# A change to a kernel

A Trainium2 kernel in raw Bass. Each change is traced through the code before it is run; then its result is given, and at the end why.

## The inputs

From the reference program:

~~~python
D_MODEL = 1024
BATCH = 1
SEQ = 1024
DEPTH = 1
DEC_BATCH = 1
DEC_SEQ = 32
PAST_LEN = 512
CHUNK = 64
NORM_EPS = 1e-6
ML_HEADS = 4
ML_HEAD_DIM = 128
ML_WIDTH = ML_HEADS * ML_HEAD_DIM
SWA_HEADS = 8
SWA_KV_HEADS = 2
SWA_GROUP = SWA_HEADS // SWA_KV_HEADS
SWA_HEAD_DIM = 64
SWA_WIDTH = SWA_HEADS * SWA_HEAD_DIM
SWA_KV_WIDTH = SWA_KV_HEADS * SWA_HEAD_DIM
WINDOW = 128
WINDOW_CHUNKS = WINDOW // CHUNK
ROPE_THETA = 500000.0
ROPE_DIM = SWA_HEAD_DIM // 4
MIX_WIDTH = ML_WIDTH + SWA_WIDTH
IN_SPLITS = (ML_WIDTH, 2 * ML_WIDTH, 3 * ML_WIDTH, 4 * ML_WIDTH, 4 * ML_WIDTH + ML_HEADS, 4 * ML_WIDTH + 2 * ML_HEADS, 4 * ML_WIDTH + 2 * ML_HEADS + SWA_WIDTH, 4 * ML_WIDTH + 2 * ML_HEADS + SWA_WIDTH + SWA_KV_WIDTH)
IN_COLS = 4 * ML_WIDTH + 2 * ML_HEADS + SWA_WIDTH + 2 * SWA_KV_WIDTH
PEER_HEADS = 8
N_KEYS = 128
N_EXPERTS = N_KEYS * N_KEYS
PEER_TOPK = 16
PEER_KEY_DIM = 256
PEER_HALF = PEER_KEY_DIM // 2
PEER_BLOCK = 128
~~~

The reference program's inputs, by name, type and shape:

~~~text
x_prompt: float32 [1, 1024, 1024]
x_sample: float32 [1, 32, 1024]
cache_swa_k: float32 [1, 1, 128, 2, 64]
cache_swa_v: float32 [1, 1, 128, 2, 64]
state_mlstm_c: float32 [1, 1, 4, 128, 128]
state_mlstm_n: float32 [1, 1, 4, 128]
state_mlstm_m: float32 [1, 1, 4]
norm_mix_w: float32 [1, 1024]
w_in: float32 [1, 1024, 2824]
mlstm_if_bias: float32 [1, 8]
mlstm_norm_w: float32 [1, 512]
swa_sinks: float32 [1, 8]
w_out: float32 [1, 1024, 1024]
norm_ffn_w: float32 [1, 1024]
peer_w_q: float32 [1, 1024, 2048]
peer_sub_keys_1: float32 [1, 128, 128]
peer_sub_keys_2: float32 [1, 128, 128]
peer_u: float32 [1, 16384, 1024]
peer_v: float32 [1, 16384, 1024]
norm_final_w: float32 [1024]
~~~

## The kernel

This version passes the check below. Parts that the changes do not touch are left out, as marked.

~~~python
from contextlib import ExitStack
import concourse.bass as bass
import numpy as np
from concourse import mybir
F32 = mybir.dt.float32
U32 = mybir.dt.uint32
I32 = mybir.dt.int32
ALU = mybir.AluOpType
ACT = mybir.ActivationFunctionType
AX = mybir.AxisListType
P = 128
D = 1024
DC = D // P
SEQ = 1024
DEC = 32
PAST = 512
MH, MD = 4, 128
MW = MH * MD
QH, KVH, HD = 8, 2, 64
# ... lines 20 to 24 left out
COLS = 4 * MW + 2 * MH + QH * HD + 2 * KVH * HD
# ... lines 26 to 30 left out
PH, NK, TOPK = 8, 128, 16
QC = 2 * PH
EPS = 1e-6
BIG = 1e30
LOW = -3.0e38
TILES = 1 + SEQ // P
# ... lines 37 to 46 stand in the diff
    xp_d = x_prompt.rearrange("a s d -> (a s) d")
    xs_d = x_sample.rearrange("a s d -> (a s) d")
    u_d = peer_u.rearrange("a e d -> (a e) d")
    v_d = peer_v.rearrange("a e d -> (a e) d")
    proj_d = nc.dram_tensor("proj_scratch", (TILES * P, COLS), F32, kind="Internal").ap()
    with ExitStack() as ctx:
        def sb(name, shape, dt=F32):
            return ctx.enter_context(nc.sbuf_tensor(name, shape, dt))
# ... lines 55 to 63 stand in the diff
        cat = sb("cat", [P, D])
        h2 = sb("h2", [P, D])
        reg = sb("reg", [P, 3588])
# ... lines 67 to 77 left out
        qT = pj[:, 0:2048].rearrange("p (c t) -> p c t", c=QC)
        vx = sb("vx", [P, MH, 129])
        ct = sb("ct", [P, MH, 129])
        mb = sb("mb", [P, MH])
        mrow = sb("mrow", [MH, 1])
        ktw = sb("ktw", [P, 2 * P])
        vprev = sb("vprev", [P, P])
        kprev = sb("kprev", [P, P])
        sc = sb("sc", [P, QC, NK])
        rot = sb("rot", [P, 2 * ROT])
# ... lines 88 to 94 stand in the diff
        ea = sb("ea", [P, 12])
# ... lines 96 to 98 left out
        nr = sb("nr", [P, 4])
# ... lines 100 to 107 left out
        r2 = sb("r2", [P, 2, TOPK])
        idx = sb("idx", [P, 4, TOPK], U32)
# ... lines 110 to 112 left out
        dots = sb("dots", [P, 2, TOPK])
        gl = sb("gl", [P, TOPK])
        coef = sb("coef", [P, 2, TOPK])
        diag = sb("diag", [P, NV, P])
        yo = sb("yo", [P, D])
# ... lines 118 to 124 stand in the diff
        iota_i = sb("iota_i", [P, TOPK], I32)
        iota = sb("iota", [P, TOPK])
        bias8 = sb("bias8", [P, 8])
        sink8 = sb("sink8", [P, QH])
        mnw = sb("mnw", [P, MW])
        ffw = sb("ffw", [P, D])
        fiw = sb("fiw", [P, D])
        kT = sb("kT", [P, 2, NK])
        epsc = sb("epsc", [P, 1])
        x1 = [ring[:, b, :] for b in range(2)]
# ... lines 135 to 156 stand in the diff
        qk_transposed, mqT_ready, mkT_ready = sem("qk_transposed"), sem("mqT_ready"), sem("mkT_ready")
        sums_ready, qk_ready, grow_ready = sem("sums_ready"), sem("qk_ready"), sem("grow_ready")
        gb_ready, dT_ready, exparg_ready, ex_ready = sem("gb_ready"), sem("dT_ready"), sem("exparg_ready"), sem("ex_ready")
        wT_ready, num_ready, inter_ready = sem("wT_ready"), sem("num_ready"), sem("inter_ready")
        ssq_ready, dc_ready, state_ready, mrms_ready = sem("ssq_ready"), sem("dc_ready"), sem("state_ready"), sem("mrms_ready")
        rope_ready, qr_ready, swa_transposed = sem("rope_ready"), sem("qr_ready"), sem("swa_transposed")
        sqT_ready, skT_ready, swa_scored = sem("sqT_ready"), sem("skT_ready"), sem("swa_scored")
        smarg_ready, probs_ready, probs_transposed = sem("smarg_ready"), sem("probs_ready"), sem("probs_transposed")
        pT_act, pT_dve, attn_ready, cat_ready = sem("pT_act"), sem("pT_dve"), sem("attn_ready"), sem("cat_ready")
        rows_transposed, t8_act, t8_dve = sem("rows_transposed"), sem("t8_act"), sem("t8_dve")
        mixed_ready, x2_ready, rms2_ready, h2_ready = sem("mixed_ready"), sem("x2_ready"), sem("rms2_ready"), sem("h2_ready")
        query_ready, qT_ready, keys_scored, sc_ready = sem("query_ready"), sem("qT_ready"), sem("keys_scored"), sem("sc_ready")
        topk_done, pool_step, dve_step = sem("topk_done"), sem("pool_step"), sem("dve_step")
        u_in = [sem(f"u_in{i}") for i in range(NU)]
        v_in = [sem(f"v_in{i}") for i in range(NV)]
        u_free, v_free = sem("u_free"), sem("v_free")
        dots_done, gelu_ready, coef_ready, diag_ready = sem("dots_done"), sem("gelu_ready"), sem("coef_ready"), sem("diag_ready")
        acc_set, acc_done, yrms_ready, y_ready, y_out = sem("acc_set"), sem("acc_done"), sem("yrms_ready"), sem("y_ready"), sem("y_out")
        outs_done, st_ready, st_copied, st_out = sem("outs_done"), sem("st_ready"), sem("st_copied"), sem("st_out")
        def copy_probs(eng, half, n):
            copy = eng.copy if half == 0 else eng.tensor_copy
            src = mx[:, 2 * half:2 * half + 2, :].rearrange("p b (h w t) -> p (b h) w t", h=2, w=2)
            dst = pT[:, 4 * half:4 * half + 4, :, :]
            copy(dst[:, :, 0, 0:n], src[:, :, 0, 0:n])
            copy(dst[0:n, :, 1, 0:n], src[0:n, :, 1, 0:n])
# ... lines 182 to 192 stand in the diff
                if isinstance(m, int) and m == 0:
# ... lines 194 to 229 stand in the diff
                sp.dma_start(pj[0:n, :], proj_d[bass.ds(m * P, n), :]).then_inc(p_in, 16)
                sp.dma_start(rot[0:n, :], rot_tab[bass.ds(m * P, n), :]).then_inc(p_in, 16)
            def load_x(m):
                sp.wait_ge(acc_set, m)
                sp.dma_start(xt[:, :], xp_d[bass.ds((m - 1) * P, P), :]).then_inc(x_in, 16)
            def store_y(m):
                sp.wait_ge(y_ready, m + 1)
                sp.dma_start(y[bass.ds(m * P, P), :], yo[:, :]).then_inc(y_out, 16)
            def store_state(c, n_, m_, count):
                sp.wait_ge(st_copied, count)
# ... lines 240 to 250 stand in the diff
            store_state(cs, ns, ms, 1)
# ... lines 252 to 260 left out
            sp.dma_start(vp[0, 0].rearrange("s g d -> s (g d)"), vprev[:, :]).then_inc(outs_done, 16)
# ... lines 262 to 264 left out
            sp.wait_ge(outs_done, 16 * 6)
# ... lines 266 to 279 stand in the diff
            pool.memset(wmask[0:CHUNK, :, WIN + CHUNK:], -BIG)
# ... lines 281 to 283 left out
            pool.memset(wmask[:, 0, 0:WIN], -BIG)
# ... lines 285 to 316 stand in the diff
            def rms1(m, b, n, nth):
                act.wait_ge(x1_in[b], 16 * nth)
                if not (isinstance(m, int) and m == 0):
                    act.wait_ge(h1_ready, m)
                if not (isinstance(m, int) and m < 2):
                    act.wait_ge(chunk_ready, 6 * (m - 1))
                S.activation(hT1[b][0:n, :, :].rearrange("p k t -> p (k t)"), x1[b][0:n, :], ACT.Square, accum_out=nr[0:n, 0:1])
                act.drain()
                S.activation(nr[0:n, 1:2], nr[0:n, 0:1], ACT.Sqrt, scale=1.0 / D, bias=epsc[0:n, 0:1])
# ... lines 326 to 356 stand in the diff
                S.copy(cat[0:MH, 512:640], mx[0:MH, 1, 0:P])
                act.drain().then_inc(st_copied, 1)
            def mix(s, m, n):
# ... lines 360 to 418 left out
                elif 33 <= s <= 36:
                    g = s - 33
                    act.wait_ge(query_ready, 4 * m + g + 1)
                    S.copy(qT[:, 4 * g:4 * g + 4, 0:n], mx[:, g, :].rearrange("p (c t) -> p c t", c=4)[:, :, 0:n])
# ... lines 423 to 435 stand in the diff
                    S.activation(gl[:, :], dots[:, h % 2, :], ACT.Gelu)
                    act.drain().then_inc(gelu_ready, 1)
                    for k in range(TOPK):
# ... lines 439 to 448 stand in the diff
                    act.wait_ge(y_out, 16 * m)
                S.activation(yo[:, :], acc[:, :], ACT.Square, accum_out=yr[:, 0:1])
# ... lines 451 to 457 stand in the diff
            with act.Fori(0, TILES - 2) as j:
# ... lines 459 to 462 left out
        def _(dve):
# ... lines 464 to 466 left out
            dve.wait_ge(pool_const, 1)
            dve.wait_ge(const_in, 16 * 8)
# ... lines 469 to 474 stand in the diff
                V.reciprocal(nr[0:n, 2:3], nr[0:n, 1:2])
                dve.drain()
                V.scalar_tensor_tensor(h1[b][0:n, :], x1[b][0:n, :], nr[0:n, 2:3], nmw[0:n, :], ALU.mult, ALU.mult)
# ... lines 478 to 515 stand in the diff
                    V.tensor_tensor(g8[0:n, :], pj[0:n, OFF_G:OFF_SQ], bias8[0:n, :], ALU.add)
# ... lines 517 to 519 left out
                    V.scalar_tensor_tensor(gab[0:n, 0, :], g8[0:n, 4:8], -1.0, g8[0:n, 4:8], ALU.mult, ALU.max)
# ... lines 521 to 527 stand in the diff
                    dve.drain().then_inc(mkT_ready, 1)
# ... lines 529 to 645 left out
                elif s == 29:
                    dve.wait_ge(rms2_ready, m + 1)
                    V.reciprocal(nr[0:n, 2:3], nr[0:n, 1:2])
# ... lines 649 to 655 stand in the diff
                dve.drain()
                if part == 0:
                    if m is not None:
                        dve.wait_ge(sc_ready, m + 1)
                        dve.sem_inc(dve_step, 1)
# ... lines 661 to 694 left out
                elif part == 9:
                    for a in range(2):
                        V.tensor_tensor(oh[:, a], oh[:, a], bc(i2f[:, a, :].unsqueeze(1), P, TOPK, TOPK), ALU.mult)
# ... lines 698 to 704 stand in the diff
                V.reciprocal(ez[:, 1:2], ez[:, 0:1])
                dve.drain()
                V.scalar_tensor_tensor(coef[:, h % 2, :], gl[:, :], ez[:, 1:2], ew[:, :], ALU.mult, ALU.mult)
                dve.drain().then_inc(coef_ready, 1)
            def finish(m):
# ... lines 710 to 712 left out
                V.scalar_tensor_tensor(yo[:, :], acc[:, :], yr[:, 2:3], fiw[:, :], ALU.mult, ALU.mult)
# ... lines 714 to 743 stand in the diff
            dve.wait_ge(st_out, 16 * 3)
# ... lines 745 to 748 left out
            tile(0, DEC, (1, P))
# ... lines 750 to 756 stand in the diff
            T = nc.tensor
            def transpose1(m, b, n):
                pe.wait_ge(h1_ready, m + 1)
                if not (isinstance(m, int) and m == 0):
# ... lines 761 to 804 stand in the diff
                for h in range(MH):
                    T.transpose(mx[:, 0, h * P:(h + 1) * P], ct[:, h, 0:MD], ident[:, :])
                T.transpose(mx[0:MH, 1, 0:P], ct[:, :, MD:MD + 1].rearrange("p h a -> p (h a)"), ident[:, :]).then_inc(st_ready, 1)
            def mix(s, m, n):
                if s == 1:
# ... lines 810 to 814 left out
                    for a, off in ((0, OFF_Q), (1, OFF_K)):
                        for h in range(MH):
                            last = T.transpose(mx[:, 2 + a, h * P:h * P + n], pj[0:n, off + h * MD:off + (h + 1) * MD], ident[0:n, 0:n])
# ... lines 818 to 827 stand in the diff
                    for h in range(MH):
# ... lines 829 to 853 left out
                elif s == 14:
# ... lines 855 to 857 left out
                    T.transpose(mx[:, 1, 0:n], pj[0:n, OFF_SK:OFF_SV], ident[0:n, 0:n]).then_inc(swa_transposed, 1)
# ... lines 859 to 887 left out
                elif s in (25, 26):
                    half = s - 25
                    if half == 0:
# ... lines 891 to 897 stand in the diff
                        last.then_inc(mixed_ready, 1)
                elif 32 <= s <= 35:
# ... lines 900 to 905 stand in the diff
                            last = T.matmul(mx[:, s - 32, i * P:i * P + n], wq_s[:, k, c * NK:(c + 1) * NK], t8[:, k, 0:n], start=k == 0, stop=k == DC - 1)
                    last.then_inc(query_ready, 1)
# ... lines 908 to 914 stand in the diff
                if not (isinstance(m, int) and m == 0):
                    pe.wait_ge(y_ready, m)
# ... lines 917 to 938 stand in the diff
# ... lines 939 to 970 left out
~~~

## The check

Each version is built for the chip and then run in the instruction-level simulator with its race detector on. The run must end, and the outputs must be finite and agree with the reference within bounds. A version can fail by a data race, a semaphore race, a deadlock, NaN or inf, wrong values, a read of memory that it has not written, or a refusal by the build. The simulator fills memory that was never written with NaN and refuses most reads of bytes that still belong to an earlier tile.

## Change 1, to the kernel above

~~~diff
--- before.py
+++ after.py
@@ -37,10 +37,19 @@
 NU = 4
 NV = 4
 STEPS = 39
-LAST_SLOT = 90
+EARLY = 25
 PC = [(c, min(512, COLS - c)) for c in range(0, COLS, 512)]
-def step_at(slot):
-    return [s for s in range(STEPS) if s * LAST_SLOT // STEPS == slot]
+SPREAD = {0: 16, 1: 90}
+BESIDE = [[0, 1], [2, 3], [4, 5], [6, 7, 8], [9, 10], [11, 12, 13, 14], [15, 16], [17, 18, 19], [20, 21], [22, 23], [24], []]
+def heads_of(m):
+    return PH * DEC // P if isinstance(m, int) and m == 0 else PH
+def heads_before(m):
+    return 0 if isinstance(m, int) and m == 0 else PH * m - (PH - PH * DEC // P)
+def ring_head(m, h):
+    return h if isinstance(m, int) and m == 0 else h + PH * DEC // P
+def step_at(slot, m):
+    spread = SPREAD[0 if isinstance(m, int) and m == 0 else 1]
+    return [s for s in range(STEPS) if s * spread // STEPS == slot]
 def program(nc, x_prompt, x_sample, cache_k, cache_v, st_c, st_n, st_m, norm_mix_w, w_in, if_bias, mnorm_w, sinks,
             w_out, norm_ffn_w, w_q, keys_1, keys_2, peer_u, peer_v, norm_final_w, rot_tab,
             y, kp, vp, cp, np_, mp, ks, vs, cs, ns, ms):
@@ -55,9 +64,9 @@
         def sem(name):
             return ctx.enter_context(nc.semaphore(name))
         weights = sb("weights", [P, DC * 2 * PH * NK + DC * D])
-        win_s = weights[:, 0:DC * COLS].rearrange("p (k c) -> p k c", k=DC)
-        wq_s = weights[:, 0:DC * QC * NK].rearrange("p (k c) -> p k c", k=DC)
-        wout_s = weights[:, DC * QC * NK:].rearrange("p (k c) -> p k c", k=DC)
+        win_s = [weights[:, DC * c0:DC * (c0 + w)].rearrange("p (k c) -> p k c", k=DC) for c0, w in PC]
+        wout_s = weights[:, 0:DC * D].rearrange("p (k c) -> p k c", k=DC)
+        wq_s = weights[:, DC * D:].rearrange("p (k c) -> p k c", k=DC)
         ring = sb("ring", [P, NU + NV, D])
         pj = sb("pj", [P, COLS])
         xt = sb("xt", [P, D])
@@ -88,7 +97,7 @@
         rt = reg[:, 1024:1024 + 4 * (QH + KVH) * ROT].rearrange("p (i h r) -> p i h r", i=4, r=ROT)
         g8 = sb("g8", [P, 8])
         gab = sb("gab", [P, 3, MH])
-        lf = sb("lf", [P, MH])
+        lf = sb("lf", [P, 2, MH])
         acol = sb("acol", [P, MH])
         bsum = sb("bsum", [P, 8])
         rows = sb("rows", [MH, 3, P])
@@ -118,7 +127,7 @@
         yr = sb("yr", [P, 3])
         ident = sb("ident", [P, P])
         triu = sb("triu", [P, P])
-        ntriu = sb("ntriu", [P, P])
+        rept = sb("rept", [P, P])
         dmask = sb("dmask", [P, P])
         ones = sb("ones", [P, P])
         wmask = sb("wmask", [P, 2, 2 * P])
@@ -135,22 +144,22 @@
         h1 = [ring[:, 2 + b, :] for b in range(2)]
         hT1 = [ring[:, 4 + b, :].rearrange("p (k t) -> p k t", k=DC) for b in range(2)]
         nmw = ring[:, 6, :]
-        po = [pj[:, :], reg[:, 0:COLS]]
-        r1 = nr
+        po = [(sc[:, :, :].rearrange("p c k -> p (c k)") if c < 4 else yo)[:, c % 4 * 512:c % 4 * 512 + PC[c][1]] for c in range(6)]
         mx = ctx.enter_context(nc.psum_tensor("mx", [P, 4, 512], F32))
         h2p = ctx.enter_context(nc.psum_tensor("h2p", [P, D], F32))
         acc = ctx.enter_context(nc.psum_tensor("acc", [P, D], F32))
-        pbank = [mx[:, 2, :], mx[:, 3, :], h2p[:, 0:512], h2p[:, 512:], acc[:, 0:512], acc[:, 512:]]
+        pbank = [acc[:, c % 2 * 512:c % 2 * 512 + PC[c][1]] for c in range(6)]
         bcol, blast = mx[:, 0, 0:4], mx[:, 0, 4:8]
         gcol, glast = mx[:, 0, 8:12], mx[:, 0, 12:16]
         brow, arow = mx[0:MH, 0, 16:144], mx[0:MH, 0, 144:272]
         const_in, pool_const, const_ready = sem("const_in"), sem("pool_const"), sem("const_ready")
-        win_in, x1_in = sem("win_in"), [sem("x1_in0"), sem("x1_in1")]
+        win_in, x1_in = [sem(f"win_in{c}") for c in range(6)], [sem("x1_in0"), sem("x1_in1")]
         rms1_ready, h1_ready, h1_transposed = sem("rms1_ready"), sem("h1_ready"), sem("h1_transposed")
         hT1_act, hT1_dve, chunk_ready = sem("hT1_act"), sem("hT1_dve"), sem("chunk_ready")
         chunk_act, chunk_dve = sem("chunk_act"), sem("chunk_dve")
-        proj_out, po_free = sem("proj_out"), sem("po_free")
-        w2_in, keysT_ready, keysT_done = sem("w2_in"), sem("keysT_ready"), sem("keysT_done")
+        proj_out = [sem(f"proj_out{c}") for c in range(6)]
+        wout_in, wq_in, h2p_set = sem("wout_in"), sem("wq_in"), sem("h2p_set")
+        keysT_ready = sem("keysT_ready")
         state_in, stateT_ready, state_set = sem("state_in"), sem("stateT_ready"), sem("state_set")
         p_in, x_in = sem("p_in"), sem("x_in")
         gates_ready, softplus_ready, lf_ready = sem("gates_ready"), sem("softplus_ready"), sem("lf_ready")
@@ -182,11 +191,6 @@
         block = ctx.enter_context(nc.Block())
         @block.sync
         def _(sp):
-            for dst, src in ((nmw, norm_mix_w[0]), (ffw[:, :], norm_ffn_w[0]), (fiw[:, :], norm_final_w),
-                             (mnw[:, :], mnorm_w[0]), (bias8[:, :], if_bias[0]), (sink8[:, :], sinks[0])):
-                sp.dma_start(dst, src.partition_broadcast(P)).then_inc(const_in, 16)
-            sp.dma_start(cat[:, 0:P], keys_1[0]).then_inc(const_in, 16)
-            sp.dma_start(cat[:, P:2 * P], keys_2[0]).then_inc(const_in, 16)
             def load_x1(m, b):
                 if not isinstance(m, int) or m >= 2:
                     sp.wait_ge(h1_ready, m - 1)
@@ -194,36 +198,6 @@
                     sp.dma_start(x1[b][0:DEC, :], xs_d).then_inc(x1_in[b], 16)
                 else:
                     sp.dma_start(x1[b], xp_d[bass.ds((m - 1) * P, P), :]).then_inc(x1_in[b], 16)
-            def store_proj(m, b, n):
-                sp.wait_ge(chunk_act, 3 * m + 3)
-                sp.wait_ge(chunk_dve, 3 * m + 3)
-                sp.dma_start(proj_d[bass.ds(m * P, n), :], po[b][0:n, :]).then_inc(proj_out, 16)
-                sp.wait_ge(proj_out, 16 * (m + 1))
-                sp.sem_inc(po_free, 1)
-            sp.sem_inc(po_free, 2)
-            load_x1(0, 0)
-            load_x1(1, 1)
-            for k in range(DC):
-                sp.dma_start(win_s[:, k, :], w_in[0, k * P:(k + 1) * P, :]).then_inc(win_in, 16)
-            load_x1(2, 0)
-            store_proj(0, 0, DEC)
-            with sp.Fori(0, TILES // 2 - 1) as j:
-                load_x1(2 * j + 3, 1)
-                store_proj(2 * j + 1, 1, P)
-                load_x1(2 * j + 4, 0)
-                store_proj(2 * j + 2, 0, P)
-            store_proj(TILES - 2, 1, P)
-            store_proj(TILES - 1, 0, P)
-            sp.wait_ge(chunk_ready, 6 * TILES)
-            sp.dma_start(wout_s, w_out[0].rearrange("(k p) c -> p k c", p=P)).then_inc(w2_in, 16)
-            sp.dma_start(wq_s, w_q[0].rearrange("(k p) c -> p k c", p=P)).then_inc(w2_in, 16)
-            sp.wait_ge(keysT_done, 1)
-            sp.dma_start(cat[:, 0:MW].rearrange("e (h d) -> e h d", h=MH), st_c[0, 0].rearrange("h e d -> e h d")).then_inc(state_in, 16)
-            sp.dma_start(cat[0:MH, 512:640], st_n[0, 0]).then_inc(state_in, 16)
-            sp.dma_start(cat[:, 640:768], cache_k[0, 0].rearrange("s g d -> s (g d)")).then_inc(state_in, 16)
-            sp.dma_start(vprev[:, :], cache_v[0, 0].rearrange("s g d -> s (g d)")).then_inc(state_in, 16)
-            sp.dma_start(mb[:, :], st_m[0, 0].partition_broadcast(P)).then_inc(state_in, 16)
-            sp.dma_start(mrow[:, :], st_m[0, 0].rearrange("(h a) -> h a", a=1)).then_inc(state_in, 16)
             def load_p(m, n):
                 if not (isinstance(m, int) and m == 0):
                     sp.wait_ge(keys_scored, m)
@@ -240,11 +214,57 @@
                 sp.dma_start(c[0, 0].rearrange("h e d -> e h d"), cat[:, 0:MW].rearrange("e (h d) -> e h d", h=MH)).then_inc(st_out, 16)
                 sp.dma_start(n_[0, 0], cat[0:MH, 512:640]).then_inc(st_out, 16)
                 sp.dma_start(m_[0, 0].rearrange("(h a) -> h a", a=1), mrow[:, :]).then_inc(st_out, 16)
-            load_p(0, DEC)
-            sp.wait_ge(const_ready, 1)
+            load_x1(0, 0)
+            for dst, src in ((nmw, norm_mix_w[0]), (ffw[:, :], norm_ffn_w[0]), (fiw[:, :], norm_final_w),
+                             (mnw[:, :], mnorm_w[0]), (bias8[:, :], if_bias[0]), (sink8[:, :], sinks[0])):
+                sp.dma_start(dst, src.partition_broadcast(P)).then_inc(const_in, 16)
+            sp.dma_start(h2[:, 0:P], keys_1[0]).then_inc(const_in, 16)
+            sp.dma_start(h2[:, P:2 * P], keys_2[0]).then_inc(const_in, 16)
+            for c, (c0, w) in enumerate(PC):
+                sp.dma_start(win_s[c], w_in[0, :, c0:c0 + w].rearrange("(k p) c -> p k c", p=P)).then_inc(win_in[c], 16)
+                if c == 1:
+                    load_x1(1, 1)
+            def store_proj(m, n, c):
+                sp.wait_ge(chunk_dve if c % 2 else chunk_act, 3 * m + c // 2 + 1)
+                c0, w = PC[c]
+                sp.dma_start(proj_d[bass.ds(m * P, n), c0:c0 + w], po[c][0:n, :]).then_inc(proj_out[c], 16)
+            sp.dma_start(cat[:, 0:MW].rearrange("e (h d) -> e h d", h=MH), st_c[0, 0].rearrange("h e d -> e h d")).then_inc(state_in, 16)
+            sp.dma_start(cat[0:MH, 512:640], st_n[0, 0]).then_inc(state_in, 16)
+            sp.dma_start(cat[:, 640:768], cache_k[0, 0].rearrange("s g d -> s (g d)")).then_inc(state_in, 16)
+            sp.dma_start(vprev[:, :], cache_v[0, 0].rearrange("s g d -> s (g d)")).then_inc(state_in, 16)
+            sp.dma_start(mb[:, :], st_m[0, 0].partition_broadcast(P)).then_inc(state_in, 16)
+            sp.dma_start(mrow[:, :], st_m[0, 0].rearrange("(h a) -> h a", a=1)).then_inc(state_in, 16)
+            sp.wait_ge(pool_const, 1)
             sp.dma_start(xt[0:DEC, :], xs_d).then_inc(x_in, 16)
             for old, new in ((cache_k, ks), (cache_v, vs)):
                 sp.dma_start(new[0, 0, 0:WIN - DEC], old[0, 0, DEC:WIN]).then_inc(outs_done, 16)
+            load_x1(2, 0)
+            for c in range(6):
+                store_proj(0, DEC, c)
+            for c in range(6):
+                sp.wait_ge(proj_out[c], 16)
+            load_p(0, DEC)
+            for m in (1, 2):
+                load_x1(m + 2, m % 2)
+                for c in range(6):
+                    store_proj(m, P, c)
+            with sp.Fori(0, TILES // 2 - 2) as j:
+                for i in (0, 1):
+                    load_x1(2 * j + i + 5, (i + 1) % 2)
+                    for c in range(6):
+                        store_proj(2 * j + i + 3, P, c)
+            for c in range(6):
+                store_proj(TILES - 2, P, c)
+            for c in range(6):
+                sp.wait_ge(chunk_ready, 6 * (TILES - 1) + c + 1)
+                if c == 1:
+                    sp.dma_start(wout_s, w_out[0].rearrange("(k p) c -> p k c", p=P)).then_inc(wout_in, 16)
+                elif c > 1:
+                    k = 2 * (c - 2)
+                    sp.dma_start(wq_s[:, k:k + 2, :], w_q[0, k * P:(k + 2) * P, :].rearrange("(k p) c -> p k c", p=P)).then_inc(wq_in, 16)
+                store_proj(TILES - 1, P, c)
+            for c in range(6):
+                sp.wait_ge(proj_out[c], 16 * TILES)
             sp.wait_ge(rope_ready, 1)
             sp.dma_start(ks[0, 0, WIN - DEC:WIN].rearrange("s g d -> s (g d)"), pj[0:DEC, OFF_SK:OFF_SV]).then_inc(outs_done, 16)
             sp.dma_start(vs[0, 0, WIN - DEC:WIN].rearrange("s g d -> s (g d)"), pj[0:DEC, OFF_SV:COLS]).then_inc(outs_done, 16)
@@ -266,14 +286,13 @@
             sp.wait_ge(y_out, 16 * TILES)
         @block.gpsimd
         def _(pool):
-            for t, v in ((ident, 0.0), (triu, 1.0), (ntriu, -1.0), (dmask, 0.0), (ones, 1.0), (wmask, 0.0), (sc, 0.0),
-                         (h2, 0.0), (dots, 0.0), (xt, 0.0), (ea, 0.0)):
+            for t, v in ((ident, 0.0), (triu, 1.0), (rept, 0.0), (dmask, 0.0), (ones, 1.0), (wmask, 0.0), (xt, 0.0), (ea, 0.0)):
                 pool.memset(t[:], v)
             pool.iota(iota_i[:, :], [[1, TOPK]], base=0, channel_multiplier=0)
             pool.drain()
             pool.affine_select(out=ident[:, :], in_=ident[:, :], compare_op=ALU.not_equal, fill=1.0, base=0,
                                pattern=[[-1, P]], channel_multiplier=1)
-            for t, fill in ((triu, 0.0), (ntriu, 0.0), (dmask, BIG)):
+            for t, fill in ((triu, 0.0), (dmask, BIG)):
                 pool.affine_select(out=t[:, :], in_=t[:, :], compare_op=ALU.is_ge, fill=fill, base=0,
                                    pattern=[[1, P]], channel_multiplier=-1)
             pool.drain()
@@ -285,32 +304,32 @@
             pool.drain().then_inc(pool_const, 1)
             pool.sem_inc(u_free, NU)
             pool.sem_inc(v_free, NV)
-            def gather_u(g, h, k, n):
+            def gather_u(g, h, k):
                 if k == 0:
                     pool.wait_ge(topk_done, g + 1)
                 pool.wait_ge(u_free, TOPK * g + k + 1)
                 pool.sem_inc(pool_step, 1)
-                pool.indirect_dma_start(ring[0:n, k % NU, :], None, u_d,
-                                        bass.IndirectOffsetOnAxis(ap=idx[0:n, h % 4, k:k + 1], axis=0)).then_inc(u_in[k % NU], 16)
-            def gather_v(g, h, k, n):
+                pool.indirect_dma_start(ring[:, k % NU, :], None, u_d,
+                                        bass.IndirectOffsetOnAxis(ap=idx[:, h % 4, k:k + 1], axis=0)).then_inc(u_in[k % NU], 16)
+            def gather_v(g, h, k):
                 pool.wait_ge(v_free, TOPK * g + k + 1)
                 pool.sem_inc(pool_step, 1)
-                pool.indirect_dma_start(ring[0:n, NU + k % NV, :], None, v_d,
-                                        bass.IndirectOffsetOnAxis(ap=idx[0:n, h % 4, k:k + 1], axis=0)).then_inc(v_in[k % NV], 16)
-            def tile(m, n, last):
-                for h in range(PH):
+                pool.indirect_dma_start(ring[:, NU + k % NV, :], None, v_d,
+                                        bass.IndirectOffsetOnAxis(ap=idx[:, h % 4, k:k + 1], axis=0)).then_inc(v_in[k % NV], 16)
+            def tile(m, last):
+                heads = heads_of(m)
+                for h in range(heads):
+                    g = heads_before(m) + h
                     for k in range(TOPK):
-                        if h < PH - 1:
-                            gather_u(PH * m + h + 1, h + 1, k, n)
-                        elif not last:
-                            gather_u(PH * (m + 1), 0, k, P)
-                        gather_v(PH * m + h, h, k, n)
+                        if h < heads - 1 or not last:
+                            gather_u(g + 1, ring_head(m, h + 1), k)
+                        gather_v(g, ring_head(m, h), k)
             for k in range(TOPK):
-                gather_u(0, 0, k, DEC)
-            tile(0, DEC, False)
+                gather_u(0, 0, k)
+            tile(0, False)
             with pool.Fori(0, TILES - 2) as j:
-                tile(j + 1, P, False)
-            tile(TILES - 1, P, True)
+                tile(j + 1, False)
+            tile(TILES - 1, True)
         @block.scalar
         def _(act):
             S = nc.scalar
@@ -326,31 +345,24 @@
                 act.drain().then_inc(rms1_ready, 1)
             def hT1_copy(m, b, n):
                 act.wait_ge(h1_transposed, m + 1)
-                S.copy(hT1[b][:, 0:4, 0:n], mx[:, 0, :].rearrange("p (k t) -> p k t", k=4)[:, :, 0:n])
+                S.copy(hT1[b][:, 0:4, 0:n], h2p[:, 0:512].rearrange("p (k t) -> p k t", k=4)[:, :, 0:n])
                 act.drain().then_inc(hT1_act, 1)
-            def chunk_copy(m, b, n, c):
+            def chunk_copy(m, n, c):
                 act.wait_ge(chunk_ready, 6 * m + c + 1)
-                act.wait_ge(po_free, m + 1)
-                c0, w = PC[c]
-                S.copy(po[b][0:n, c0:c0 + w], pbank[c][0:n, 0:w])
+                if not (isinstance(m, int) and m == 0):
+                    act.wait_ge(proj_out[c], 16 * m)
+                S.copy(po[c][0:n, :], pbank[c][0:n, :])
                 act.drain().then_inc(chunk_act, 1)
-            def proj_tile(m, b, n, nth, last=False):
+            def proj_tile(m, b, n, nth, beside=None, last=False):
                 if not last:
                     rms1(m + 1, 1 - b, P, nth)
-                chunk_copy(m, b, n, 0)
-                chunk_copy(m, b, n, 2)
-                if not last:
-                    hT1_copy(m + 1, 1 - b, P)
-                chunk_copy(m, b, n, 4)
-            act.wait_ge(const_ready, 1)
-            rms1(0, 0, DEC, 1)
-            hT1_copy(0, 0, DEC)
-            proj_tile(0, 0, DEC, 1)
-            with act.Fori(0, TILES // 2 - 1) as j:
-                proj_tile(2 * j + 1, 1, P, j + 2)
-                proj_tile(2 * j + 2, 0, P, j + 2)
-            proj_tile(TILES - 2, 1, P, TILES // 2 + 1)
-            proj_tile(TILES - 1, 0, P, 0, last=True)
+                for c in range(6):
+                    if c == 3 and not last:
+                        hT1_copy(m + 1, 1 - b, P)
+                    if c % 2 == 0:
+                        chunk_copy(m, n, c)
+                    for s in beside[c] if beside else ():
+                        mix(s, 0, DEC)
             def copy_state_out(count):
                 act.wait_ge(st_ready, count)
                 S.copy(cat[:, 0:MW], mx[:, 0, :])
@@ -423,13 +435,16 @@
                     act.drain().then_inc(qT_ready, 1)
                 elif s == 38:
                     act.wait_ge(keys_scored, m + 1)
-                    if not (isinstance(m, int) and m == 0):
-                        act.wait_ge(topk_done, PH * m)
-                    S.copy(sc[0:n, :, :].rearrange("p c k -> p (c k)"), mx[0:n, :, :].rearrange("p b c -> p (b c)"))
+                    if isinstance(m, int) and m == 0:
+                        S.copy(sc[:, 0:4, :].rearrange("p c k -> p (c k)"), mx[:, 0, :])
+                    else:
+                        act.wait_ge(topk_done, heads_before(m))
+                        S.copy(sc[:, :, :].rearrange("p c k -> p (c k)"), mx[:, :, :].rearrange("p b c -> p (b c)"))
                     act.drain().then_inc(sc_ready, 1)
             def tile(m, n, nxt):
-                for h in range(PH):
-                    g = PH * m + h
+                one = rept if isinstance(m, int) and m == 0 else ident
+                for h in range(heads_of(m)):
+                    g = heads_before(m) + h
                     act.wait_ge(dots_done, g + 1)
                     act.wait_ge(topk_done, g + 1)
                     S.activation(ew[:, :], top[:, h % 2, :], ACT.Exp, bias=ntop[:, h % 2:h % 2 + 1], accum_out=ez[:, 0:1])
@@ -439,10 +454,10 @@
                         if k == 0:
                             act.wait_ge(coef_ready, g + 1)
                         act.wait_ge(v_free, TOPK * g + k + 1)
-                        S.activation(diag[:, k % NV, :], ident[:, :], ACT.Copy, scale=coef[:, h % 2, k:k + 1])
+                        S.activation(diag[:, k % NV, :], one[:, :], ACT.Copy, scale=coef[:, h % 2, k:k + 1])
                         act.drain().then_inc(diag_ready, 1)
                         if nxt:
-                            for s in step_at(TOPK * h + k):
+                            for s in step_at(TOPK * h + k, m):
                                 mix(s, *nxt)
                 act.wait_ge(acc_done, m + 1)
                 if not (isinstance(m, int) and m == 0):
@@ -451,7 +466,18 @@
                 act.drain()
                 S.activation(yr[:, 1:2], yr[:, 0:1], ACT.Sqrt, scale=1.0 / D, bias=epsc[:, 0:1])
                 act.drain().then_inc(yrms_ready, 1)
-            for s in range(STEPS):
+            act.wait_ge(const_ready, 1)
+            rms1(0, 0, DEC, 1)
+            hT1_copy(0, 0, DEC)
+            proj_tile(0, 0, DEC, 1)
+            proj_tile(1, 1, P, 2, BESIDE[:6])
+            proj_tile(2, 0, P, 2, BESIDE[6:])
+            with act.Fori(0, TILES // 2 - 2) as j:
+                proj_tile(2 * j + 3, 1, P, j + 3)
+                proj_tile(2 * j + 4, 0, P, j + 3)
+            proj_tile(TILES - 2, 1, P, TILES // 2 + 1)
+            proj_tile(TILES - 1, 0, P, 0, last=True)
+            for s in range(EARLY, STEPS):
                 mix(s, 0, DEC)
             copy_state_out(1)
             tile(0, DEC, (1, P))
@@ -469,6 +495,9 @@
             V.tensor_copy(iota[:, :], iota_i[:, :])
             V.memset(vx[:, :, 128:129], 1.0)
             V.memset(epsc[:, :], EPS)
+            for q in range(P // DEC):
+                r = slice(q * DEC, (q + 1) * DEC)
+                V.tensor_copy(rept[r, 0:DEC], ident[r, r])
             dve.drain().then_inc(const_ready, 1)
             def norm1(m, b, n):
                 dve.wait_ge(rms1_ready, m + 1)
@@ -478,38 +507,32 @@
                 dve.drain().then_inc(h1_ready, 1)
             def hT1_copy(m, b, n):
                 dve.wait_ge(h1_transposed, m + 1)
-                V.tensor_copy(hT1[b][:, 4:8, 0:n], mx[:, 1, :].rearrange("p (k t) -> p k t", k=4)[:, :, 0:n])
+                V.tensor_copy(hT1[b][:, 4:8, 0:n], h2p[:, 512:].rearrange("p (k t) -> p k t", k=4)[:, :, 0:n])
                 dve.drain().then_inc(hT1_dve, 1)
-            def chunk_copy(m, b, n, c):
+            def chunk_copy(m, n, c):
                 dve.wait_ge(chunk_ready, 6 * m + c + 1)
-                dve.wait_ge(po_free, m + 1)
-                c0, w = PC[c]
-                V.tensor_copy(po[b][0:n, c0:c0 + w], pbank[c][0:n, 0:w])
+                if not (isinstance(m, int) and m == 0):
+                    dve.wait_ge(proj_out[c], 16 * m)
+                V.tensor_copy(po[c][0:n, :], pbank[c][0:n, :])
                 dve.drain().then_inc(chunk_dve, 1)
-            def proj_tile(m, b, n, last=False):
+            def proj_tile(m, b, n, beside=None, last=False):
                 if not last:
                     norm1(m + 1, 1 - b, P)
-                chunk_copy(m, b, n, 1)
-                if not last:
-                    hT1_copy(m + 1, 1 - b, P)
-                chunk_copy(m, b, n, 3)
-                chunk_copy(m, b, n, 5)
-            norm1(0, 0, DEC)
-            hT1_copy(0, 0, DEC)
-            proj_tile(0, 0, DEC)
-            with dve.Fori(0, TILES // 2 - 1) as j:
-                proj_tile(2 * j + 1, 1, P)
-                proj_tile(2 * j + 2, 0, P)
-            proj_tile(TILES - 2, 1, P)
-            proj_tile(TILES - 1, 0, P, last=True)
-            dve.wait_ge(keysT_ready, 1)
-            V.tensor_copy(kT[:, :, :].rearrange("p a k -> p (a k)"), mx[:, 0, 0:2 * NK])
-            dve.drain().then_inc(keysT_done, 1)
-            dve.wait_ge(stateT_ready, 1)
-            V.tensor_copy(ct[:, :, 0:MD], mx[:, 0, :].rearrange("p (h e) -> p h e", h=MH))
-            V.tensor_copy(ct[:, :, MD:MD + 1], mx[:, 1, 0:MH].rearrange("p (h a) -> p h a", a=1))
-            V.tensor_copy(ktw[:, 0:P], mx[:, 2, 0:P])
-            dve.drain().then_inc(state_set, 1)
+                for c in range(6):
+                    if c == 3 and not last:
+                        hT1_copy(m + 1, 1 - b, P)
+                    if c % 2:
+                        chunk_copy(m, n, c)
+                    for s in beside[c] if beside else ():
+                        mix(s, 0, DEC)
+            def set_state():
+                dve.wait_ge(keysT_ready, 1)
+                V.tensor_copy(kT[:, :, :].rearrange("p a k -> p (a k)"), mx[:, 3, 0:2 * NK])
+                dve.wait_ge(stateT_ready, 1)
+                V.tensor_copy(ct[:, :, 0:MD], mx[:, 0, :].rearrange("p (h e) -> p h e", h=MH))
+                V.tensor_copy(ct[:, :, MD:MD + 1], mx[:, 1, 0:MH].rearrange("p (h a) -> p h a", a=1))
+                V.tensor_copy(ktw[:, 0:P], mx[:, 2, 0:P])
+                dve.drain().then_inc(state_set, 1)
             def mix(s, m, n):
                 if s == 0:
                     dve.wait_ge(p_in, 32 * (m + 1))
@@ -521,7 +544,9 @@
                     dve.drain().then_inc(gates_ready, 1)
                 elif s == 2:
                     dve.wait_ge(softplus_ready, m + 1)
-                    V.scalar_tensor_tensor(lf[0:n, :], g8[0:n, 4:8], 0.0, gab[0:n, 2, :], ALU.min, ALU.subtract)
+                    V.scalar_tensor_tensor(lf[0:n, 0, :], g8[0:n, 4:8], 0.0, gab[0:n, 2, :], ALU.min, ALU.subtract)
+                    dve.drain()
+                    V.tensor_scalar(lf[0:n, 1, :], lf[0:n, 0, :], -1.0, None, ALU.mult)
                     dve.drain().then_inc(lf_ready, 1)
                     dve.wait_ge(qk_transposed, m + 1)
                     V.tensor_copy(qkT[:, 4:8, 0:n], mx[:, 3, :].rearrange("p (h t) -> p h t", h=4)[:, :, 0:n])
@@ -649,7 +674,7 @@
                     dve.drain()
                     V.scalar_tensor_tensor(h2[0:n, :], xt[0:n, :], nr[0:n, 2:3], ffw[0:n, :], ALU.mult, ALU.mult)
                     dve.drain().then_inc(h2_ready, 1)
-            def topk(g, h, part, m=None):
+            def topk(h, turn, part, m=None):
                 s1, s2 = sc[:, 2 * h, :], sc[:, 2 * h + 1, :]
                 cd = cand[:, :, :].rearrange("p a b -> p (a b)")
                 tp = top[:, h % 2, :]
@@ -698,7 +723,7 @@
                     dve.drain()
                     V.tensor_reduce(r2[:, :, :], oh[:, :, :, :], AX.X, ALU.add)
                 elif part == 10:
-                    V.scalar_tensor_tensor(idx[:, h % 4, :], r2[:, 0, :], float(NK), r2[:, 1, :], ALU.mult, ALU.add)
+                    V.scalar_tensor_tensor(idx[:, turn % 4, :], r2[:, 0, :], float(NK), r2[:, 1, :], ALU.mult, ALU.add)
                     dve.drain().then_inc(topk_done, 1)
             def weigh(g, h):
                 dve.wait_ge(gelu_ready, g + 1)
@@ -714,30 +739,48 @@
                 dve.drain().then_inc(y_ready, 1)
             def tile(m, n, nxt):
                 first = isinstance(m, int) and m == 0
-                dve.drain()
-                V.tensor_copy(h2p[:, :], h2[:, :])
-                dve.drain()
-                for h in range(PH):
-                    g = PH * m + h
+                if first:
+                    dve.wait_ge(h2p_set, 1)
+                else:
+                    dve.drain()
+                    V.tensor_copy(h2p[:, :], h2[:, :])
+                    dve.drain()
+                heads = heads_of(m)
+                for h in range(heads):
+                    g = heads_before(m) + h
                     for k in range(TOPK):
                         dve.wait_ge(u_in[k % NU], 16 * (TOPK // NU * g + k // NU + 1))
-                        V.scalar_tensor_tensor(ring[0:n, k % NU, :], ring[0:n, k % NU, :], 1.0, h2p[0:n, :], ALU.mult, ALU.mult,
-                                               accum_out=dots[0:n, h % 2, k:k + 1]).then_inc(u_free, 1)
+                        V.scalar_tensor_tensor(ring[:, k % NU, :], ring[:, k % NU, :], 1.0, h2p[:, :], ALU.mult, ALU.mult,
+                                               accum_out=dots[:, h % 2, k:k + 1]).then_inc(u_free, 1)
                         if k == TOPK - 1:
                             dve.drain().then_inc(dots_done, 1)
                         if k == 1 and not (first and h == 0):
-                            weigh(g - 1, (h - 1) % PH)
+                            weigh(g - 1, (h - 1) % 2)
                         if k == 2 and h == 1 and not first:
                             finish(m - 1)
-                        if k <= 10 and h < PH - 1:
-                            topk(g + 1, h + 1, k)
-                        elif k <= 10 and nxt:
-                            topk(g + 1, 0, k, m + 1)
+                        if k <= 10 and h < heads - 1:
+                            topk(h + 1, ring_head(m, h + 1), k)
+                        elif k <= 10 and nxt and not first:
+                            topk(0, ring_head(1, 0), k, m + 1)
                         slot = TOPK * (h - 1) + k
                         if nxt and slot >= 0:
-                            for s in step_at(slot):
+                            for s in step_at(slot, m):
                                 mix(s, *nxt)
-            for s in range(STEPS):
+                if first:
+                    for part in range(11):
+                        topk(0, ring_head(1, 0), part, 1)
+            norm1(0, 0, DEC)
+            hT1_copy(0, 0, DEC)
+            proj_tile(0, 0, DEC)
+            set_state()
+            proj_tile(1, 1, P, BESIDE[:6])
+            proj_tile(2, 0, P, BESIDE[6:])
+            with dve.Fori(0, TILES // 2 - 2) as j:
+                proj_tile(2 * j + 3, 1, P)
+                proj_tile(2 * j + 4, 0, P)
+            proj_tile(TILES - 2, 1, P)
+            proj_tile(TILES - 1, 0, P, last=True)
+            for s in range(EARLY, STEPS):
                 mix(s, 0, DEC)
             for part in range(11):
                 topk(0, 0, part, 0)
@@ -750,7 +793,7 @@
             with dve.Fori(0, TILES - 2) as j:
                 tile(j + 1, P, (j + 2, P))
             tile(TILES - 1, P, None)
-            weigh(PH * TILES - 1, PH - 1)
+            weigh(heads_before(TILES) - 1, 1)
             finish(TILES - 1)
         @block.tensor
         def _(pe):
@@ -761,44 +804,37 @@
                     pe.wait_ge(hT1_act, m)
                     pe.wait_ge(hT1_dve, m)
                 for k in range(DC):
-                    last = T.transpose(mx[:, k // 4, k % 4 * P:k % 4 * P + n], h1[b][0:n, k * P:(k + 1) * P], ident[0:n, 0:n])
+                    last = T.transpose(h2p[:, k * P:k * P + n], h1[b][0:n, k * P:(k + 1) * P], ident[0:n, 0:n])
                 last.then_inc(h1_transposed, 1)
             def project(m, b, n, c):
                 if c == 0:
                     pe.wait_ge(hT1_act, m + 1)
                     pe.wait_ge(hT1_dve, m + 1)
-                if not (isinstance(m, int) and m == 0):
-                    pe.wait_ge(chunk_dve if c % 2 else chunk_act, 3 * m - 3 + c // 2 + 1)
-                c0, w = PC[c]
+                first = isinstance(m, int) and m == 0
+                if first:
+                    pe.wait_ge(win_in[c], 16)
+                if not (first and c < 2):
+                    pe.wait_ge(chunk_dve if c % 2 else chunk_act, 3 * m + c // 2)
                 for k in range(DC):
-                    last = T.matmul(pbank[c][0:n, 0:w], hT1[b][:, k, 0:n], win_s[:, k, c0:c0 + w], start=k == 0, stop=k == DC - 1)
+                    last = T.matmul(pbank[c][0:n, :], hT1[b][:, k, 0:n], win_s[c][:, k, :], start=k == 0, stop=k == DC - 1)
                 last.then_inc(chunk_ready, 1)
-            def proj_tile(m, b, n, last=False):
-                for c in range(3):
+            def proj_tile(m, b, n, beside=None, last=False):
+                for c in range(6):
+                    if c == 3 and not last:
+                        transpose1(m + 1, 1 - b, P)
                     project(m, b, n, c)
-                if not last:
-                    transpose1(m + 1, 1 - b, P)
-                for c in range(3, 6):
-                    project(m, b, n, c)
-            pe.wait_ge(const_ready, 1)
-            transpose1(0, 0, DEC)
-            pe.wait_ge(win_in, 16 * DC)
-            proj_tile(0, 0, DEC)
-            with pe.Fori(0, TILES // 2 - 1) as j:
-                proj_tile(2 * j + 1, 1, P)
-                proj_tile(2 * j + 2, 0, P)
-            proj_tile(TILES - 2, 1, P)
-            proj_tile(TILES - 1, 0, P, last=True)
-            for a in range(2):
-                last = T.transpose(mx[:, 0, a * NK:(a + 1) * NK], cat[:, a * P:(a + 1) * P], ident[:, :])
-            last.then_inc(keysT_ready, 1)
-            pe.wait_ge(keysT_done, 1)
-            pe.wait_ge(state_in, 16 * 6)
-            for h in range(MH):
-                T.transpose(mx[:, 0, h * P:(h + 1) * P], cat[:, h * P:(h + 1) * P], ident[:, :])
-            T.transpose(mx[:, 1, 0:MH], cat[0:MH, 512:640], ident[0:MH, 0:MH])
-            T.transpose(mx[:, 2, 0:P], cat[:, 640:768], ident[:, :]).then_inc(stateT_ready, 1)
-            pe.wait_ge(state_set, 1)
+                    for s in beside[c] if beside else ():
+                        mix(s, 0, DEC)
+            def transpose_state():
+                for a in range(2):
+                    last = T.transpose(mx[:, 3, a * NK:(a + 1) * NK], h2[:, a * P:(a + 1) * P], ident[:, :])
+                last.then_inc(keysT_ready, 1)
+                pe.wait_ge(state_in, 16 * 6)
+                for h in range(MH):
+                    T.transpose(mx[:, 0, h * P:(h + 1) * P], cat[:, h * P:(h + 1) * P], ident[:, :])
+                T.transpose(mx[:, 1, 0:MH], cat[0:MH, 512:640], ident[0:MH, 0:MH])
+                T.transpose(mx[:, 2, 0:P], cat[:, 640:768], ident[:, :]).then_inc(stateT_ready, 1)
+                pe.wait_ge(state_set, 1)
             def store_state(count):
                 pe.wait_ge(state_ready, 1 if count == 1 else TILES)
                 pe.wait_ge(sc_ready, 1 if count == 1 else TILES)
@@ -818,10 +854,10 @@
                     last.then_inc(qk_transposed, 1)
                 elif s == 3:
                     pe.wait_ge(lf_ready, m + 1)
-                    T.matmul(bcol[0:n, :], triu[0:n, 0:n], lf[0:n, :], start=True, stop=True)
-                    T.matmul(blast, ones[0:n, :], lf[0:n, :], start=True, stop=True)
-                    T.matmul(brow[:, 0:n], lf[0:n, :], triu[0:n, 0:n], start=True, stop=True)
-                    T.matmul(arow[:, 0:n], lf[0:n, :], ntriu[0:n, 0:n], start=True, stop=False)
+                    T.matmul(bcol[0:n, :], triu[0:n, 0:n], lf[0:n, 0, :], start=True, stop=True)
+                    T.matmul(blast, ones[0:n, :], lf[0:n, 0, :], start=True, stop=True)
+                    T.matmul(brow[:, 0:n], lf[0:n, 0, :], triu[0:n, 0:n], start=True, stop=True)
+                    T.matmul(arow[:, 0:n], lf[0:n, 1, :], triu[0:n, 0:n], start=True, stop=False)
                     T.matmul(arow[:, 0:n], g8[0:n, 0:4], ident[0:n, 0:n], start=False, stop=True).then_inc(sums_ready, 1)
                     pe.wait_ge(mqT_ready, m + 1)
                     pe.wait_ge(mkT_ready, m + 1)
@@ -891,7 +927,7 @@
                         pe.wait_ge(t8_act, 2 * m + 1)
                         pe.wait_ge(t8_dve, 2 * m + 1)
                         if isinstance(m, int) and m == 0:
-                            pe.wait_ge(w2_in, 32)
+                            pe.wait_ge(wout_in, 16)
                     for k in range(DC):
                         last = T.matmul(mx[0:n, 2 + half, :], t8[:, k, 0:n], wout_s[:, k, half * 512:half * 512 + 512], start=k == 0, stop=k == DC - 1)
                     if half:
@@ -900,6 +936,8 @@
                     if s == 32:
                         pe.wait_ge(t8_act, 2 * m + 2)
                         pe.wait_ge(t8_dve, 2 * m + 2)
+                        if isinstance(m, int) and m == 0:
+                            pe.wait_ge(wq_in, 16 * 4)
                     for i in range(4):
                         c = 4 * (s - 32) + i
                         for k in range(DC):
@@ -908,7 +946,12 @@
                 elif s == 37:
                     pe.wait_ge(qT_ready, 4 * (m + 1))
                     for c in range(QC):
-                        last = T.matmul(mx[0:n, c // 4, c % 4 * NK:(c % 4 + 1) * NK], qT[:, c, 0:n], kT[:, c % 2, :], start=True, stop=True)
+                        if n == P:
+                            out = mx[:, c // 4, c % 4 * NK:(c % 4 + 1) * NK]
+                        else:
+                            q, half = c // 2 % 4 * DEC, c // 8 * 2 + c % 2
+                            out = mx[q:q + DEC, 0, half * NK:(half + 1) * NK]
+                        last = T.matmul(out, qT[:, c, 0:n], kT[:, c % 2, :], start=True, stop=True)
                     last.then_inc(keys_scored, 1)
             def tile(m, n, nxt):
                 pe.wait_ge(x2_ready, m + 1)
@@ -917,22 +960,39 @@
                 for half in range(2):
                     last = T.matmul(acc[:, half * 512:half * 512 + 512], ident[:, :], xt[:, half * 512:half * 512 + 512], start=True, stop=False)
                 last.then_inc(acc_set, 1)
-                for h in range(PH):
-                    g = PH * m + h
+                if isinstance(m, int) and m == 0:
+                    for q in range(P // DEC):
+                        for half in range(2):
+                            cols = slice(half * 512, half * 512 + 512)
+                            last = T.matmul(h2p[q * DEC:(q + 1) * DEC, cols], ident[0:DEC, 0:DEC], h2[0:DEC, cols], start=True, stop=True)
+                    last.then_inc(h2p_set, 1)
+                for h in range(heads_of(m)):
+                    g = heads_before(m) + h
                     for k in range(TOPK):
                         pe.wait_ge(v_in[k % NV], 16 * (TOPK // NV * g + k // NV + 1))
                         pe.wait_ge(diag_ready, TOPK * g + k + 1)
-                        end = h == PH - 1 and k == TOPK - 1
+                        end = h == heads_of(m) - 1 and k == TOPK - 1
                         for half in range(2):
-                            last = T.matmul(acc[:, half * 512:half * 512 + 512], diag[0:n, k % NV, :],
-                                            ring[0:n, NU + k % NV, half * 512:half * 512 + 512], start=False, stop=end)
+                            last = T.matmul(acc[:, half * 512:half * 512 + 512], diag[:, k % NV, :],
+                                            ring[:, NU + k % NV, half * 512:half * 512 + 512], start=False, stop=end)
                         last.then_inc(v_free, 1)
                         if end:
                             pe.drain().then_inc(acc_done, 1)
                         if nxt:
-                            for s in step_at(TOPK * h + k):
+                            for s in step_at(TOPK * h + k, m):
                                 mix(s, *nxt)
-            for s in range(STEPS):
+            pe.wait_ge(const_ready, 1)
+            transpose1(0, 0, DEC)
+            proj_tile(0, 0, DEC)
+            transpose_state()
+            proj_tile(1, 1, P, BESIDE[:6])
+            proj_tile(2, 0, P, BESIDE[6:])
+            with pe.Fori(0, TILES // 2 - 2) as j:
+                proj_tile(2 * j + 3, 1, P)
+                proj_tile(2 * j + 4, 0, P)
+            proj_tile(TILES - 2, 1, P)
+            proj_tile(TILES - 1, 0, P, last=True)
+            for s in range(EARLY, STEPS):
                 mix(s, 0, DEC)
             store_state(1)
             tile(0, DEC, (1, P))
~~~

### Trace

1. The diff, in order.
 - Constants: `LAST_SLOT` goes. New are `EARLY = 25`, `SPREAD = {0: 16, 1: 90}`, `BESIDE`, `heads_of` (2 for tile 0, else 8), `heads_before`, `ring_head`, and `step_at(slot, m)`.
 - `weights`: `win_s` becomes six column pieces, with `wout_s` at 0:8192 and `wq_s` above it.
 - `lf` gains a plane, and `rept` replaces `ntriu`.
 - `po` moves to slices of `sc` and `yo`; `pbank` moves to the halves of `acc`.
 - Semaphores: `win_in` and `proj_out` become lists. `wout_in`, `wq_in` and `h2p_set` are new; `po_free`, `w2_in` and `keysT_done` go.
 - sp: the load and store order is rewritten.
 - pool: memsets of `sc`, `h2` and `dots` go, gathers take all 128 rows, and tile 0 has 2 heads.
 - act, dve and pe: `mix(s, 0, DEC)` for s below 25 runs beside projection tiles 1 and 2. Transposes use `h2p`.
 - pe: tile 0 scores are packed in partition quadrants, `h2` is replicated to `h2p`, and `arow` uses `lf[:, 1]`.

2. Weights overlay. Pieces 0 and 1 hold columns 0:8192, exactly `wout_s`, which is loaded after `chunk_ready` reaches 6*8+2 = 50, so their last matmuls are done. At c=2, `wq_s` k=0:2 covers 8192:12288, which is piece 2. At c=5 it covers 20480:24576 over piece 5 (8*264 = 2112 columns from 20480), after 54. The pieces match. `wq_in` reaches 64 and the PE waits for 16*4.

3. Projection banks. `project` waits for `3 * m + c // 2`. At m=0, c=2 it wants `chunk_act` 1, given after chunk 0 left `acc` half 0. At m=1, c=0 it wants 3, given after chunk 4. At m=8, c=5 it wants `chunk_dve` 26, that is 24 plus chunks 1 and 3. The alternation closes.

4. Tile 0 packing. For c=0..15, head c//2 sits at partitions 32*(head%4), slot pair head//4. Thus `sc[:, 0:2]` holds heads 0..3 and `sc[:, 2:4]` holds heads 4..7. Output starts 0, 32, 64 and 96 are column-tile starts that the Trainium skill's tensor-engine page allows. `rept[p, p % 32] = 1` is built from `ident` blocks before `const_ready`, and its other columns are zero from pool. The weighted rows therefore sum back to 32 tokens. `dots`, no longer memset, is now written on all rows. The replicated `h2p` reads only `h2[0:DEC]`, which the mix wrote. The values look right.

5. Counts. `heads_before(1)` = 8-6 = 2 and `heads_before(2)` = 10. Ring heads are 0, 1 in tile 0, then 2..9 modulo 4. Parity of `h % 2` holds because 2 and 8 are both even. `topk_done` before `sc` is overwritten at m=1 is 2, which tile 0's heads supply. This agrees.

6. Reuse of `sc` as `po`. Is `store_proj(8, P, 0)` finished before act writes `sc[:, 0:4, :]` at s=38, m=0? Only sp waits for `proj_out[0]` at 16*9. That wait is followed by stores and by `store_state`, which itself waits for `st_copied`, after step 38. The nearest chain is `wq_in`, whose last load was issued after that store. The Trainium skill's DMA page says issue order on a queue does not order completion. This is a possible race. A detector that orders one queue's DMAs would not show it. `yo` is safe: tile 0's act runs mix for tile 1, which hangs on the `p_in` loads that sp issues after waiting for every `proj_out`.

7. The compressed spread in tile 0. With 16, `s * 16 // 39` is 0 for s = 0, 1, 2 (32//39 = 0), 1 for s = 3 and 4 (48//39, 64//39), and 15 for s = 38. With the old 90, slot 0 held only s = 0, since 90//39 = 2. Does any engine now need a step of another engine that sits behind its own output?

8. DVE in tile 0. Its slot is `TOPK * (h - 1) + k`, so slot 0 falls at h=1, k=0. There it calls `mix(0)`, `mix(1)` and `mix(2)` for m=1. `weigh(g - 1, ...)` runs under `if k == 1 and not (first and h == 0)`, so head 0 is weighed at h=1, k=1, one trip later. Only `weigh` increments `coef_ready`.
 In `mix(2)` the DVE executes `dve.wait_ge(softplus_ready, m + 1)` and `dve.wait_ge(qk_transposed, m + 1)`, both for 2.

9. PE in tile 0. At h=0, k=0 it waits for `diag_ready` to reach `TOPK * g + k + 1` = 1, and only after the `acc` matmuls does it call `step_at(0, m)`. Its `qk_transposed` increment for m=1 is in step 1, so it comes after `diag_ready` 1. Tile 0's own step 1 gave only the first increment.

10. ACT in tile 0. At h=0, k=0 it has `act.wait_ge(coef_ready, g + 1)`, that is 1, before `S.activation(diag[:, k % NV, :], one[:, :], ...)` and before its own mix steps for tile 1. The `diag_ready` increment follows that write.

11. The ring closes: DVE at h=1, k=0 in `mix(2)` waits for `qk_transposed` 2; PE needs `diag_ready` 1; ACT needs `coef_ready` 1; DVE gives that at h=1, k=1, after `mix(2)`. Could an earlier call break it? `mix(s, 1, P)` is issued nowhere before `tile(0, DEC, (1, P))`; the early calls all pass m=0. `weigh(0, 0)` has no earlier call either, since h=0 is excluded by `first and h == 0`. Pool is not part of the ring: it supplies `gather_u` for g=1, k=0 before `gather_v` for g=0, so DVE does reach the slot.
 Under the old spread, slot 0 held only step 0, where DVE waits for `p_in`. Step 1 came at slot 2, after `weigh`. Tiles 1 to 7 keep 90 and stay free of this.

12. The cycle of steps 8 to 11 needs no particular timing, so it is certain on every schedule. The `sc` overlap of step 6 comes earlier in the program but depends on how DMA completion is ordered. The forecast is a hang in tile 0 at its second head, with a data race as the second candidate.

Verdict before the run: it deadlocks (chance of passing: 3 in 100).

### Result

The version deadlocked.

~~~text
DeadlockException: Deadlock detected!
simulate(): machine quiescent with 14 timeline(s) still parked — deadlock:
  Core 0: DVE waits for ACT, ACT waits for DVE.
  The program has branches, so an instruction said to be still to come may never run.
  Core 0: DVE is stuck at I-5801 (TensorScalarPtr, kernel.py:547): softplus_ready (Sem135) is 1 and must be >= 2. ACT I-3900 (Drain, just before kernel.py:380) would add 1, but comes 8 instructions after I-3893, where ACT is stuck; 1 more instruction would add to it.
  Core 0: ACT is stuck at I-3893 (EventSemaphore, just before kernel.py:457): coef_ready (Sem193) is 0 and must be >= 1. DVE I-5814 (Drain, just before kernel.py:556) would add 1, but comes 10 instructions after I-5801, where DVE is stuck; 17 more instructions would add to it.
  Core 0: SP is stuck at I-10611 (FusedRegOps, just before kernel.py:204): keys_scored (Sem176) is 1 and must be >= 2. PE I-8734 (Matmult, kernel.py:954) would add 1, but comes 313 instructions after I-8389, where PE is stuck; 1 more instruction would add to it.
  Core 0: PE is stuck at I-8389 (Matmult, kernel.py:976): diag_ready (Sem194) is 0 and must be >= 1. ACT I-3895 (Drain, just before kernel.py:374) would add 1, but comes 2 instructions after I-3893, where ACT is stuck; 287 more instructions would add to it.
  Core 0: PL is stuck at I-512 (EventS
~~~

## Trying a fix

Steps 8 to 11 found it: DVE (I-5801) waits for `softplus_ready` 2 in `mix(2, 1, P)`, while ACT (I-3893) waits for `coef_ready` 1, due from `weigh(0, 0)` at `k == 1`. A repair must weigh head 0 before slot 0's mix steps; the message is cut at PL.

~~~diff
--- before.py
+++ after.py
@@ -755,5 +755,5 @@
                         if k == TOPK - 1:
                             dve.drain().then_inc(dots_done, 1)
-                        if k == 1 and not (first and h == 0):
+                        if k == (0 if first else 1) and not (first and h == 0):
                             weigh(g - 1, (h - 1) % 2)
                         if k == 2 and h == 1 and not first:
~~~

In tile 0 `coef_ready` reaches 1 before `mix(0)` to `mix(2)` for tile 1. `weigh(0, 0)` needs only `gelu_ready` 1, which follows `dots_done` 1 from head 0. At slot j PE needs 13 + j rows of u consumed and DVE has consumed 17 + j, so the rings keep moving. Later tiles keep `k == 1`. The risk is a second fault in tiles 1 to 8, not yet reached, or in left-out mix steps now packed more closely; that is the smaller likelihood. Chance of passing: 72 in 100.

The patched version passed the check.

The run confirms that the cycle is gone and that tiles 1 to 8 hide no fault the check reports; the patched version was not run on a chip. The patch cures the fault and keeps the spread of 16. It gives up the overlap of head 1's `k == 1` product with ACT's exp and gelu. "must weigh head 0 before slot 0's mix steps" is too strong: by the printed lines a `step_at` that leaves only step 0 in slot 0 would also break this cycle, though it was not run.

## Why change 1 failed

The deciding rule comes from the code: an engine waits in its own program order, so a wait placed ahead of the increment that releases its supplier never ends. Before the change the spread of 90 protected these lines: step 1 stood in slot 2 and step 2 in slot 4, both after `weigh`. A chip would hang too, since neither of the two waits can be met. Not run there.

The trace in hindsight. The forecast was right about the hang. Steps 7, 8 and 10 decided it.

Step 11 is false in one link: "in `mix(2)` waits for `qk_transposed` 2". The first wait in that step is `softplus_ready`, and DVE stops there. The ring is DVE and ACT alone, with PE outside it. Step 8 had quoted both waits. The ACT lines that add `softplus_ready` are left out; the message supplies them.

Step 6's "possible race" on `sc` is not one, and its lines are unchanged in the patched version. The store only reads `sc`. It and the later `wq_s` loads go out from sp with 128 partitions outermost, so by the Trainium skill's DMA page both run over the same 16 engines. Within one ring a later packet's write comes after an earlier packet's read. PE waits for the full `wq_in` count of 64 before it makes the query that ACT's step 38 depends on, so the store has read `sc` by then.

To carry over. When a change packs interleaved steps into fewer slots, list each engine's waits and increments in order, and check that no wait needs, directly or through other engines, an increment that the same engine gives only later. Here the wait in `mix(2)` needed the increment in `weigh`.
